# A change to a kernel

A Trainium2 kernel in Tile. Each change is traced through the code before it is run; then its result is given, and at the end why.

## The inputs

From the reference program:

~~~python
D_MODEL = 1024
BATCH = 1
SEQ = 256
DEPTH = 2
ROPE_THETA = 500000.0
NORM_EPS = 1e-6
Q_BLOCK = 128
MLA_HEADS = 8
MLA_NOPE_DIM = 64
MLA_ROPE_DIM = 32
MLA_QK_DIM = MLA_NOPE_DIM + MLA_ROPE_DIM
MLA_V_DIM = 64
MLA_Q_RANK = 384
MLA_KV_RANK = 256
CONV_CH = 512
CONV_WIDTH = 31
NSA_HEADS = 8
NSA_KV_GROUPS = 2
NSA_HEAD_DIM = 64
NSA_ROPE_DIM = NSA_HEAD_DIM // 4
NSA_N_BRANCH = 3
CMP_BLOCK = 32
CMP_STRIDE = 16
CMP_HIDDEN = 128
SLC_BLOCK = 64
SLC_TOP_N = 16
WINDOW = 512
NSA_Q_BLOCK = 64
FORCED_BLOCK_SCORE = 1e6
N_MIXERS = 3
D_FF = 4 * D_MODEL
IN_SPLITS = (
    MLA_Q_RANK,
    MLA_KV_RANK,
    MLA_ROPE_DIM,
    2 * CONV_CH,
    NSA_HEADS * NSA_HEAD_DIM,
    2 * NSA_N_BRANCH * NSA_KV_GROUPS * NSA_HEAD_DIM,
    NSA_N_BRANCH * NSA_HEADS,
    N_MIXERS * D_MODEL,
)
D_IN = sum(IN_SPLITS)
SPLIT_IDX = tuple(int(v) for v in np.cumsum(IN_SPLITS)[:-1])
kernel_name = "hybrid_mla_conformer_nsa_block"
~~~

The reference program's inputs, by name, type and shape:

~~~text
x: float32 [1, 256, 1024]
g_mix: float32 [2, 1024]
w_in: float32 [2, 1024, 6072]
g_cq: float32 [2, 384]
g_ckv: float32 [2, 256]
w_uq: float32 [2, 384, 768]
w_ukv: float32 [2, 256, 1024]
g_q_mla: float32 [2, 96]
g_k_mla: float32 [2, 96]
w_o_mla: float32 [2, 512, 1024]
b_glu: float32 [2, 1024]
w_dw: float32 [2, 31, 512]
b_dw: float32 [2, 512]
g_conv_ln: float32 [2, 512]
b_conv_ln: float32 [2, 512]
w_conv_out: float32 [2, 512, 1024]
b_conv_out: float32 [2, 1024]
pe_cmp_k: float32 [2, 32, 64]
pe_cmp_v: float32 [2, 32, 64]
w_cmp_k1: float32 [2, 2048, 128]
w_cmp_k2: float32 [2, 128, 64]
w_cmp_v1: float32 [2, 2048, 128]
w_cmp_v2: float32 [2, 128, 64]
g_q_nsa: float32 [2, 64]
g_k_nsa: float32 [2, 64]
w_o_nsa: float32 [2, 512, 1024]
w_out: float32 [2, 1024, 1024]
g_ffn: float32 [2, 1024]
w_ff1: float32 [2, 1024, 4096]
w_ff2: float32 [2, 4096, 1024]
~~~

## The kernel

This version passes the check below. Parts that the changes do not touch are left out, as marked.

~~~python
from contextlib import ExitStack
import numpy as np
import concourse.bass as bass
import concourse.tile as tile
from concourse import mybir
from concourse._compat import with_exitstack
F32 = mybir.dt.float32
R32 = mybir.dt.float32r
BF16 = mybir.dt.bfloat16
I32 = mybir.dt.int32
AF = mybir.ActivationFunctionType
ALU = mybir.AluOpType
AX = mybir.AxisListType
P = 128
D = 1024
T = 256
NB = T // P
DEPTH = 2
EPS = 1e-6
H = 8
QK = 96
RM = 32
RN = 16
DH = 64
FF = 4096
NCMP = 15
NEG = -1e30
_COLS = [("gffn", 8), ("gcq", 3), ("gckv", 2), ("bglu", 8), ("wdw", 124), ("bdw", 4),
         ("gln", 4), ("bln", 4), ("bco", 8), ("vq", 1), ("vk", 1), ("nq", 1), ("nk", 1),
         ("pek", 16), ("pev", 16), ("ck2", 64), ("cv2", 64)]
COL = {}
# ... lines 32 to 35 left out
NCOL = _o
_ROWS = [("qm", 32), ("qms", 32), ("km", 32), ("kms", 32), ("qn", 16), ("qns", 16), ("kn", 16), ("kns", 16)]
ROW = {}
# ... lines 39 to 42 left out
NROW = _o
_CST = [("ident", 128), ("cmask", 256), ("cosm", 64), ("sinm", 64), ("cosn", 32), ("sinn", 32),
        ("cosc", 16), ("sinc", 16), ("cmpm", 32), ("bdm", 8), ("sel4", 32)]
CST = {}
# ... lines 47 to 50 left out
NCST = _o
A_COLS = [312, 512, 512]
B_TILES = ([x for i in range(4) for x in (("ua", i), ("ug", i))]
           + [("cq", i) for i in range(3)] + [("ckv", i) for i in range(2)]
           + [("gt", i) for m in (2, 0, 1) for i in range(8 * m, 8 * m + 8)])
TAPS = (0, 4, 8, 12, 16, 20, 24, 28, 31)
TRACE = [("a",), ("a0",), ("a1",), ("glu", 0), ("a2",), ("glu", 1), ("glu", 2), ("qk", 0), ("qk", 1), ("glu", 3),
# ... lines 58 to 63 left out
URGENCY = [("mq", 0), ("mq", 1), ("qk", 0), ("a",), ("csc",), ("lr", 0), ("mk", 0), ("lr", 1), ("lr", 2), ("qk", 1),
# ... lines 65 to 68 left out
           ("wo", 2, 3), ("gt", 1, 2), ("wo", 2, 2), ("tap", 7), ("gt", 1, 3), ("wo", 0, 3), ("wo", 0, 0),
           ("wo", 0, 1), ("wo", 0, 2), ("wo", 1, 0), ("wo", 1, 1), ("wo", 1, 2), ("wo", 1, 3)]
PRIO = {s: i for i, s in enumerate(URGENCY)}
@with_exitstack
def trunk_kernel(ctx: ExitStack, tc: tile.TileContext, A, out, depth=DEPTH):
    nc = tc.nc
    cp = ctx.enter_context(tc.tile_pool(name="cp", bufs=1))
    lp = ctx.enter_context(tc.tile_pool(name="lp", bufs=2))
    wp = ctx.enter_context(tc.tile_pool(name="wp", bufs=3))
    ap_ = ctx.enter_context(tc.tile_pool(name="ap", bufs=1))
    sp = ctx.enter_context(tc.tile_pool(name="sp", bufs=2))
    pp = ctx.enter_context(tc.tile_pool(name="pp", bufs=1, space=bass.MemoryType.PSUM))
    def psum(tag, name):
        return pp.tile([P, 512], F32, tag=tag, name=name, bufs={"mm": 2, "at": 2, "pt": 2, "po": 1, "ch": 1}[tag])
    def stat(n, name, dt=F32):
        return sp.tile([P, n], dt, tag="st%d" % n, name=name, bufs=2 if n > 64 else 6)
    S2 = 5
    PA = 6
    RB = 4
    S1 = 5
    WB = 4
    BIG = 5
    mm = nc.tensor.matmul
    act = nc.scalar.activation
    tt = nc.vector.tensor_tensor
    ts = nc.vector.tensor_scalar
    stt = nc.vector.scalar_tensor_tensor
    cst = cp.tile([P, NCST], F32, name="cst")
    ident = cst[:, 0:P]
    x = cp.tile([P, NB, D], F32, name="x")
# ... lines 99 to 101 left out
    def C(n):
        o, w = CST[n]
        return cst[:, o:o + w]
    ones = cp.tile([P, P], F32, name="ones")
# ... lines 106 to 108 left out
    cosn = C("cosn").rearrange("p (b r) -> p b r", b=NB)
    sinn = C("sinn").rearrange("p (b r) -> p b r", b=NB)
    cmpm = C("cmpm").rearrange("p (b c) -> p b c", b=NB)
    def raw(src, n):
        r = wp.tile([P, 1024], F32, tag="raw", name="raw", bufs=RB)[:, :n]
        nc.sync.dma_start(out=r, in_=src)
        return r
    def piece(src, k, ring=0, half=0):
        n = src.shape[-1]
        r = raw(src, n)
        if ring == 0:
            hi = wp.tile([P, 1024], R32, tag="hi", name="hi", bufs=WB)[:, :n]
            lo = wp.tile([P, 1024], R32, tag="lo", name="lo", bufs=WB)[:, :n]
        else:
            if half == 0:
                ring2[0] = (ap_.tile([P, 2048], R32, tag="big", name="hi2", bufs=BIG),
                            ap_.tile([P, 2048], R32, tag="big", name="lo2", bufs=BIG))
            hi, lo = (t[:, half * 1024:half * 1024 + n] for t in ring2[0])
        act(hi, r, AF.Copy)
        tt(out=lo, in0=r, in1=hi.bitcast(F32), op=ALU.subtract)
        return tuple(t.rearrange("p (k n) -> p k n", k=k) for t in (hi, lo))
    ring2 = [None]
    def gemm_b(ps, wh, wl, ah, al, ks, first=True, last=True):
        n = len(ks)
        for i, (kw, ka) in enumerate(ks):
            mm(ps, lhsT=wh(kw), rhs=ah(ka), start=(first and i == 0), stop=False)
            mm(ps, lhsT=wh(kw), rhs=al(ka), start=False, stop=False)
            mm(ps, lhsT=wl(kw), rhs=ah(ka), start=False, stop=(last and i == n - 1))
    def gemm_a(ps, ah, al, wh, wl, ks, first=True, last=True):
        n = len(ks)
        for i, (kw, ka) in enumerate(ks):
            mm(ps, lhsT=ah(ka), rhs=wh(kw), start=(first and i == 0), stop=False)
            mm(ps, lhsT=ah(ka), rhs=wl(kw), start=False, stop=False)
            mm(ps, lhsT=al(ka), rhs=wh(kw), start=False, stop=(last and i == n - 1))
    def split(hi, lo, src):
        splits[0] = act(hi, src, AF.Copy)
        splits[1] = tt(out=lo, in0=src, in1=hi.bitcast(F32), op=ALU.subtract)
    def rsqrt(v, p, n, name):
        s = stat(n, name + "_s", I32)
        y = stat(n, name + "_y")
        h = stat(n, name + "_h")
        t = stat(n, name + "_t")
        s, y, h, t = s[:p], y[:p], h[:p], t[:p]
        ts(out=s, in0=v.bitcast(I32), scalar1=1, scalar2=None, op0=ALU.logical_shift_right)
        ts(out=h, in0=v, scalar1=-0.5, scalar2=None, op0=ALU.mult)
        ts(out=y.bitcast(I32), in0=s, scalar1=-1, scalar2=0x5f3759df, op0=ALU.mult, op1=ALU.add)
        for _ in range(3):
            if n == 1:
                ts(out=t, in0=y, scalar1=y, scalar2=h, op0=ALU.mult, op1=ALU.mult)
                ts(out=y, in0=t, scalar1=1.5, scalar2=y, op0=ALU.add, op1=ALU.mult)
            else:
                tt(out=t, in0=y, in1=y, op=ALU.mult)
                tt(out=t, in0=t, in1=h, op=ALU.mult)
                stt(out=y, in0=t, scalar=1.5, in1=y, op0=ALU.add, op1=ALU.mult)
        return y
    def transposed(src, b, g, hh, hl, name, c0):
        pt = psum("pt", name)
        for c in range(c0, c0 + 4):
            nc.tensor.transpose(pt[:, (c - c0) * P:(c - c0 + 1) * P], src[:, c * P:(c + 1) * P], ident)
        for c in range(c0, c0 + 4):
            pc = pt[:, (c - c0) * P:(c - c0 + 1) * P]
            hc = hh[:, c, b * P:(b + 1) * P]
            act(hc, pc, AF.Copy, scale=g[:, c:c + 1])
            stt(out=hl[:, c, b * P:(b + 1) * P], in0=pc, scalar=g[:, c:c + 1], in1=hc.bitcast(F32),
                op0=ALU.mult, op1=ALU.subtract)
    scaled = [None]
    splits = [None, None]
    tail_priority = [0]
    def normed(src, b, r, grow, hh, hl, name):
        for c0 in range(0, 8, 4):
            sl = slice(c0 * P, (c0 + 4) * P)
            xn = sp.tile([P, 512], F32, tag="s2", bufs=S2, name=name + "x")
            scaled[0] = stt(out=xn, in0=src[:, sl], scalar=r, in1=grow[:, sl], op0=ALU.mult, op1=ALU.mult)
            pt = psum("pt", name)
            for c in range(4):
                nc.tensor.transpose(pt[:, c * P:(c + 1) * P], xn[:, c * P:(c + 1) * P], ident)
            split(hh[:, c0:c0 + 4, b * P:(b + 1) * P], hl[:, c0:c0 + 4, b * P:(b + 1) * P],
                  pt.rearrange("p (c t) -> p c t", c=4))
    def sumsq_row(b, name, v):
        q = sp.tile([P, D // 2], F32, tag="s2", bufs=S2, name=name + "_q")
        s = stat(2, name + "_ss")
        for i in range(2):
            act(q, x[:, b, i * 512:(i + 1) * 512], AF.Square, accum_out=s[:, i:i + 1])
        tt(out=v, in0=s[:, 0:1], in1=s[:, 1:2], op=ALU.add)
        ts(out=v, in0=v, scalar1=1.0 / D, scalar2=EPS, op0=ALU.mult, op1=ALU.add)
        return v
    def bc(ap, shape):
        return ap.broadcast_to(shape)
    def rope(X, n, half, ct, st, name, eng=None):
        eng = eng or nc.vector
        p = X.shape[0]
        r = 2 * half
        a = sp.tile([P, n, r], F32, tag="ra%d" % (n * r), name=name + "_ra", bufs=2 if n * r > 64 else 1)[:p]
        c = sp.tile([P, n, r], F32, tag="rb%d" % (n * r), name=name + "_rb", bufs=2 if n * r > 64 else 1)[:p]
        ctb = bc(ct.rearrange("p (o r) -> p o r", o=1), [p, n, r])
        stb = bc(st.rearrange("p (o r) -> p o r", o=1), [p, n, r])
        eng.tensor_tensor(out=a, in0=X[:, :, 0:r], in1=ctb, op=ALU.mult)
        eng.tensor_tensor(out=c[:, :, 0:half], in0=X[:, :, half:r], in1=stb[:, :, 0:half], op=ALU.mult)
        eng.tensor_tensor(out=c[:, :, half:r], in0=X[:, :, 0:half], in1=stb[:, :, half:r], op=ALU.mult)
        eng.tensor_tensor(out=X[:, :, 0:r], in0=a, in1=c, op=ALU.add)
    def layer(l):
        last_layer = l == depth - 1
        cols = lp.tile([P, NCOL], F32, tag="cols", name="cols", bufs=1)
        rows = lp.tile([P, NROW], F32, tag="rows", name="rows", bufs=1)
        def K(n, i=None):
            o, w = COL[n]
            return cols[:, o:o + w] if i is None else cols[:, o + i:o + i + 1]
        def Rw(n):
            o, w = ROW[n]
            return rows[:, o:o + w]
        def s2(shape, name, dt=F32):
            return sp.tile(shape, dt, tag="s2", bufs=S2, name=name)
        def s1(name):
            return sp.tile([P, T], F32, tag="s1", bufs=S1, name=name)
        def pa(name, dt=F32):
            return sp.tile([P, 512], dt, tag="pa", bufs=PA, name=name)
        hB = lambda t: (lambda k: t[k] if isinstance(t, list) else t[:, k, :])
        hA = lambda t, b: (lambda k: t[:, k, b * P:(b + 1) * P])
        col = lambda ap: ap.rearrange("p (n o) -> p n o", o=1)
        hh = ap_.tile([P, 8, T], R32, tag="hh", name="hh", bufs=2)
        hl = ap_.tile([P, 8, T], R32, tag="hl", name="hl", bufs=2)
        grow = raw(bass.AP(tensor=A["gmix"].tensor, offset=A["gmix"].offset + l * D, ap=[[0, P], [1, D]]), D)
        vs = stat(2, "n1v")
        for b in range(NB):
            now = tc.cur_priority
            if l > 0 and b == 0:
                tc.cur_priority = tail_priority[0]
            normed(x[:, b], b, rsqrt(sumsq_row(b, "n1", vs[:, b:b + 1]), P, 1, "n1"), grow, hh, hl, "n1t")
            if b == 0:
                behind = (scaled[0], splits[0], splits[1])
            tc.cur_priority = now
        if l == 0:
            nc.sync.dma_start(out=cst[:, P:], in_=A["cst"][:, P:])
        nc.sync.dma_start(out=cols, in_=A["cols"][l])
        nc.sync.dma_start(out=rows, in_=A["rows"][l])
        def table(cs, sn, g, gs, nb, r, name):
            ct = lp.tile([P, nb, r], F32, tag=name + "c", name=name + "c", bufs=1)
            st = lp.tile([P, nb, r], F32, tag=name + "s", name=name + "s", bufs=1)
            for b in range(nb):
                nc.gpsimd.tensor_tensor(out=ct[:, b], in0=cs[:, b], in1=g, op=ALU.mult)
                nc.gpsimd.tensor_tensor(out=st[:, b], in0=sn[:, b], in1=gs, op=ALU.mult)
            return ct, st
# ... lines 251 to 253 left out
        tk_n = table(cosn, sinn, Rw("kn"), Rw("kns"), NB, RN, "tkn")
        tk_c = table(C("cosc").rearrange("p (b r) -> p b r", b=1), C("sinc").rearrange("p (b r) -> p b r", b=1),
                     Rw("kn"), Rw("kns"), 1, RN, "tkc")
        hv = lp.tile([P, 18], F32, tag="hv", name="hv", bufs=1)
# ... lines 258 to 260 left out
        def part_a(i):
            return ([psum(t, "psA%d" % i) for t in (("at", "at"), ("po", "ch"), ("at", "at"))[i]],
                    [piece(A["wA%d" % i][l, kp], 2, ring=int(i == 1), half=kp % 2) for kp in range(4)])
        def add_a(i, pw, b, kps=range(4)):
            for kp in kps:
                wh, wl = pw[1][kp]
                gemm_a(pw[0][b][:, :A_COLS[i]], hA(hh, b), hA(hl, b), lambda k: wh[:, k, :], lambda k: wl[:, k, :],
                       [(k, kp * 2 + k) for k in range(2)], first=(kp == 0), last=(kp == 3))
        def take(*names):
            ps = psum("mm", "psB")
            res = []
            for m, nm in enumerate(names):
                wh, wl = piece(A["wB"][l, B_TILES.index(nm)], 8)
                o = ps[:, m * T:(m + 1) * T]
                gemm_b(o, lambda k: wh[:, k, :], lambda k: wl[:, k, :], hB(hh), hB(hl), [(k, k) for k in range(8)])
                res.append((nm, o))
            return res, ps
        kr = ap_.tile([P, NB, 32], F32, tag="kr", name="kr")
        sg = ap_.tile([P, NB, 24], F32, tag="sg", name="sg")
        vsw = ap_.tile([P, NB, 2, P], F32, tag="vsw", name="vsw")
        nst = sp.tile([P, NB, 12], F32, tag="nst", name="nst", bufs=1)
        qS = ap_.tile([P, 8, T], R32, tag="qS", name="qS")
        kS = ap_.tile([P, 2, 4, T], R32, tag="kS", name="kS")
        kcv, qn = [], []
        ksw = nr = None
        pa01 = []
        def a_products():
            if l == 0:
                with tc.issue_after(behind[0].ins):
                    pa01.append(part_a(0))
            else:
                pa01.append(part_a(0))
            with tc.issue_after(behind[1].ins), tc.issue_after(behind[2].ins):
                pa01.append(part_a(1))
            for b in range(NB):
                for i in range(2):
                    add_a(i, pa01[i], b)
        def a_compressed():
            psA = pa01[0][0]
            for b in range(NB):
                kcv.append(s2([P, 4, 2, DH], "kcv"))
                act(kcv[b], bc(psA[b][:, 56:312].rearrange("p (x o d) -> p x o d", x=4, o=1), [P, 4, 2, DH]), AF.Copy)
                nc.vector.tensor_copy(kr[:, b, :], psA[b][:, 0:32])
                act(sg[:, b, :], psA[b][:, 32:56], AF.Tanh, scale=0.5)
            ts(out=sg, in0=sg, scalar1=0.5, scalar2=0.5, op0=ALU.mult, op1=ALU.add)
        def a_keys():
            nonlocal ksw
            psA = pa01[1][0]
            ksw = s2([P, NB, 4, DH], "ksw")
            for b in range(NB):
                pv = psA[b].rearrange("p (z v d) -> p z v d", z=2, v=2)
                act(ksw[:, b].rearrange("p (z g) d -> p z (g d)", z=2), pv[:, :, 0, :], AF.Copy)
                act(vsw[:, b], pv[:, :, 1, :], AF.Copy)
            sq = s2([P, NB, 4, DH], "nsqk")
            act(sq.rearrange("p b n d -> p (b n d)"), ksw.rearrange("p b n d -> p (b n d)"), AF.Square)
            nc.vector.tensor_reduce(out=nst[:, :, 8:12], in_=sq, axis=AX.X, op=ALU.add)
        def a_queries():
# ... lines 318 to 323 left out
            for b in range(NB):
# ... lines 325 to 329 left out
                nc.vector.tensor_reduce(out=nst[:, b, 0:8], in_=sq, axis=AX.X, op=ALU.add)
            nv = stat(24, "nv")
            ts(out=nv, in0=nst.rearrange("p b n -> p (b n)"), scalar1=1.0 / DH, scalar2=EPS, op0=ALU.mult, op1=ALU.add)
            nr = rsqrt(nv, P, 24, "nr").rearrange("p (b n) -> p b n", b=NB)
        def nsa_qk(b):
            tt(out=qn[b], in0=qn[b], in1=bc(col(nr[:, b, 0:8]), [P, 8, DH]), op=ALU.mult)
            tt(out=ksw[:, b], in0=ksw[:, b], in1=bc(col(nr[:, b, 8:12]), [P, 4, DH]), op=ALU.mult)
            rope(qn[b], 8, RN // 2, tq_n[0][:, b], tq_n[1][:, b], "rqn")
            rope(ksw[:, b], 4, RN // 2, tk_n[0][:, b], tk_n[1][:, b], "rkn")
            tc.cur_priority += (13000, -4000)[b]
            bs = slice(b * P, (b + 1) * P)
            kd = s2([P, 4, 2, DH], "kd")
            nc.gpsimd.tensor_copy(kd, bc(ksw[:, b].rearrange("p j (o d) -> p j o d", o=1), [P, 4, 2, DH]))
            pt = psum("pt", "qS_p")
            ptv = pt.rearrange("p (j t) -> p j t", j=4)
            for j in range(4):
                nc.tensor.transpose(ptv[:, j], qn[b][:, 2 * j:2 * j + 2].rearrange("p g d -> p (g d)"), ident)
            for g in range(2):
                gs, os = slice(DH * g, DH * g + DH), slice(DH - DH * g, 2 * DH - DH * g)
                qv = qS[:, g::2, bs]
                act(qv[gs], ptv[gs], AF.Copy, scale=hv[gs, 17:18])
                stt(out=qv[os], in0=ptv[gs], scalar=hv[gs, 17:18], in1=qv[gs].bitcast(F32), op0=ALU.mult, op1=ALU.subtract)
            pt = psum("pt", "kS_p")
            ptv = pt.rearrange("p (j t) -> p j t", j=4)
            for j in range(4):
                nc.tensor.transpose(ptv[:, j], kd[:, j].rearrange("p o d -> p (o d)"), ident)
            act(kS[:, 0, :, bs], ptv, AF.Copy, scale=K("nk"))
            stt(out=kS[:, 1, :, bs], in0=ptv, scalar=K("nk"), in1=kS[:, 0, :, bs].bitcast(F32),
                op0=ALU.mult, op1=ALU.subtract)
        kcS = ap_.tile([P, 2, 2, 16], R32, tag="kcS", name="kcS")
        vbd = ap_.tile([P, 4, 2, DH], F32, tag="vbd", name="vbd")
        PcT = ap_.tile([P, T], F32, tag="PcT", name="PcT")
        def compress_kv():
            KD = ap_.tile([P, 4, T], F32, tag="big", name="KD", bufs=BIG)
            for b in range(NB):
                pt = psum("ch", "KD_p")
                ptv = pt.rearrange("p (x t) -> p x t", x=4)
                for xg in range(4):
                    nc.tensor.transpose(ptv[:, xg], kcv[b][:, xg].rearrange("p o d -> p (o d)"), ident)
                act(KD[0:64, :, b * P:(b + 1) * P], ptv[0:64], AF.Copy)
                if b == 0:
                    act(KD[64:128, :, 0:P - 1], ptv[64:128, :, 1:P], AF.Copy)
                else:
                    act(KD[64:128, :, b * P - 1:(b + 1) * P - 1], ptv[64:128], AF.Copy)
            tc.cur_priority -= 3000
            for xi, (wn, pe, w2) in enumerate((("ck1", "pek", "ck2"), ("cv1", "pev", "cv2"))):
                G = s2([P, 16, 2, 16], "G")
                nc.gpsimd.memset(G.rearrange("p a g c -> p (a g c)"), 0.0)
                for ph in range(2):
                    src = KD[:, 2 * xi:2 * xi + 2, 16 * ph:16 * ph + 240].rearrange("p g (c a u) -> p a g c u", a=8, u=2)
                    for g in range(2):
                        tt(out=G[:, 8 * ph:8 * ph + 8, g, 0:NCMP], in0=src[:, :, g, :, 0],
                           in1=bc(col(K(pe)[:, 8 * ph:8 * ph + 8]), [P, 8, NCMP]), op=ALU.add)
                w1 = ap_.tile([P, 16, P], F32, tag="big", name="w1", bufs=BIG)
                for i in range(2):
                    nc.sync.dma_start(out=w1[:, 8 * i:8 * i + 8].rearrange("p k n -> p (k n)"), in_=A[wn][l, i])
                tc.cur_priority += 3000
                pq_ = psum("ch", "cmp0")
                for k in range(16):
                    mm(pq_[32 * (k % 4):32 * (k % 4) + 32, :P], lhsT=G[:, k].rearrange("p g c -> p (g c)"), rhs=w1[:, k, :],
                       start=(k < 4), stop=(k >= 12))
                hq = s1("hq")[:, :P]
# ... lines 392 to 399 left out
                if xi == 0:
                    mm(p2[:32, :DH], lhsT=s, rhs=K(w2), start=True, stop=True)
                    kx2 = sp.tile([P, 2, DH], F32, tag="kx", name="kx", bufs=1)[:32]
# ... lines 403 to 426 left out
        def compress_scores():
            pS = psum("ch", "cS")
            for b in range(NB):
                for n in range(8):
                    o = b * 256 + n * 32
                    mm(pS[:, o:o + 32], lhsT=qS[:, n, b * P:(b + 1) * P], rhs=kcS[:, n % 2].rearrange("p s c -> p (s c)"),
                       start=True, stop=True)
            Pc = s1("Pc").rearrange("p (b n c) -> p b n c", b=NB, c=16)
            pv = pS.rearrange("p (b n s c) -> p b n s c", b=NB, s=2, c=16)
            tt(out=Pc, in0=pv[:, :, :, 0], in1=bc(cmpm.rearrange("p b (o c) -> p b o c", o=1), [P, NB, 8, 16]), op=ALU.add)
            tt(out=Pc, in0=pv[:, :, :, 1], in1=Pc, op=ALU.add)
            Pcf = Pc.rearrange("p b n c -> p (b n) c")
# ... lines 439 to 445 left out
            ts(out=csm, in0=csm, scalar1=1e-30, scalar2=None, op0=ALU.max)
            crc = stat(16, "crc")
            nc.vector.reciprocal(crc, csm)
            sgv = sg.rearrange("p b (g j n) -> p b j g n", g=2, n=3)
            tc.cur_priority -= 10000
            for b in range(NB):
                cv = crc[:, b * 8:(b + 1) * 8].rearrange("p (j g) -> p j g", j=4)
                tt(out=cv, in0=cv, in1=sgv[:, b, :, :, 0], op=ALU.mult)
            tt(out=Pcf, in0=Pcf, in1=bc(col(crc), [P, 16, 16]), op=ALU.mult)
            pt = psum("ch", "PcT_p")
            for b in range(NB):
# ... lines 457 to 459 left out
        def softmax_unit(pS, n, gate, name):
            pv = pS.rearrange("p (z k) -> p z k", z=n)
            nm = stat(n, name + "m")
            Pt = pa(name + "P")
            Pv = Pt.rearrange("p (z k) -> p z k", z=n)
            sm = stat(n, name + "s")
            for z in range(n):
                nc.vector.tensor_tensor_reduce(out=Pv[:, z], in0=pv[:, z], in1=C("cmask")[:, 256 - 512 // n:], scale=-1.0, scalar=3e38,
                                               op0=ALU.add, op1=ALU.min, accum_out=nm[:, z:z + 1])
            for z in range(n):
                act(Pv[:, z], Pv[:, z], AF.Exp, scale=-1.0, bias=nm[:, z:z + 1], accum_out=sm[:, z:z + 1])
            rc = stat(n, name + "r")
            nc.vector.reciprocal(rc, sm)
            if gate is not None:
                rv = rc.rearrange("p (h z) -> p h z", z=2)
                tt(out=rv, in0=rv, in1=gate, op=ALU.mult)
            for z in range(n):
                act(Pv[:, z], Pv[:, z], AF.Copy, scale=rc[:, z:z + 1])
            now = tc.cur_priority
            tc.cur_priority += 2000
            pt = psum("pt", name + "T")
            for i in range(4):
                nc.tensor.transpose(pt[:, i * P:(i + 1) * P], Pt[:, i * P:(i + 1) * P], ident)
            PT = pa(name + "PT")
            act(PT, pt, AF.Copy)
            tc.cur_priority = now
            return PT
        sgh = sg.rearrange("p b (h n) -> p b h n", n=3)
        def nsa_attention(jp, o):
            po = psum("po", "nO")
            for b, js in ((0, (0, 1)), (1, (0,)), (1, (1,))):
# ... lines 491 to 494 left out
                for g in range(2):
                    for i, j in enumerate(js):
                        for s in range(2):
                            mm(pS[g].rearrange("p (h z k) -> p h z k", h=nj, z=2)[:, i],
                               lhsT=qS[:, 4 * jp + 2 * j + g, b * P:(b + 1) * P],
                               rhs=kS[:, s, g::2, 0:nk], start=(s == 0), stop=(s == 1))
                for g in range(2):
                    h0 = g * 4 + 2 * jp + js[0]
                    PTs.append(softmax_unit(pS[g], 2 * nj, sgh[:, b, h0:h0 + nj, 1:3], "n"))
                now = tc.cur_priority
                tc.cur_priority += 20000
                for i, j in enumerate(js):
                    for z in range(2):
                        for kb in range(b + 1):
# ... lines 509 to 519 left out
        def mla_attention(jp, o):
            po = psum("po", "mO")
            for b, hs in ((0, (0, 1, 2, 3)), (1, (0, 1)), (1, (2, 3))):
# ... lines 523 to 525 left out
                for i, hh_ in enumerate(hs):
                    h = 4 * jp + hh_
                    mm(pv[:, i], lhsT=qTm[:QK, h, b * P:(b + 1) * P], rhs=kTm[:QK, h, 0:nk], start=True, stop=True)
                PT = softmax_unit(pS, len(hs), None, "m")
                now = tc.cur_priority
                tc.cur_priority -= 6000
                for i0 in range(0, len(hs), 2):
                    for kb in range(b + 1):
                        for i in (i0, i0 + 1):
                            h = 4 * jp + hs[i]
                            gs = slice(64 * (h % 2), 64 * (h % 2) + 64)
                            c = (hs[i] // 2) * T + b * P
# ... lines 538 to 542 left out
        cq = ap_.tile([P, 5, T], F32, tag="cq", name="cq")
        sqs = []
        def low_rank(n):
            res, _ = take(*((("cq", 0),), (("cq", 1), ("cq", 2)), (("ckv", 0), ("ckv", 1)))[n])
            for (nm, i), o in res:
                act(cq[:, len(sqs)], o, AF.Copy, scale=K("gcq", i) if nm == "cq" else K("gckv", i))
                sq = s1("csq")
                act(sq, o, AF.Square)
                sqs.append(sq)
        def gemm32(ps, b, w, ks, c0, n):
            for i, k in enumerate(ks):
                mm(ps[:, :n], lhsT=cq[:, k, b * P:(b + 1) * P], rhs=w[i][:, c0:c0 + n], start=(i == 0), stop=(i == len(ks) - 1))
        cms = sp.tile([P, 4], F32, tag="cms", name="cms", bufs=1)
        rkv = None
        def low_rank_norm():
            nonlocal rkv
            pss = psum("ch", "css")
            for i0, i1, o in ((0, 3, 0), (3, 5, 2)):
                for b in range(NB):
                    for i in range(i0, i1):
                        mm(pss[:, o + b:o + b + 1], lhsT=sqs[i][:, b * P:(b + 1) * P], rhs=ones[:, 0:1],
                           start=(i == i0), stop=(i == i1 - 1))
            ts(out=cms[:, 0:2], in0=pss[:, 0:2], scalar1=EPS / 384, scalar2=EPS * EPS, op0=ALU.mult, op1=ALU.add)
            ts(out=cms[:, 2:4], in0=pss[:, 2:4], scalar1=1.0 / 256, scalar2=EPS, op0=ALU.mult, op1=ALU.add)
            rkv = rsqrt(cms[:, 2:4], P, 2, "rkv")
        krr = ap_.tile([P, NB, 32], F32, tag="krr", name="krr")
        kse = sp.tile([P, 2], F32, tag="kse", name="kse", bufs=1)
        qTm = kTm = Vm = None
        wq, wkv = [], []
        def rotary_keys():
            krs = stat(2, "krs")
            for b in range(NB):
                kq2 = stat(32, "krq")
                act(kq2, kr[:, b, :], AF.Square, accum_out=krs[:, b:b + 1])
                nc.gpsimd.tensor_copy(krr[:, b, :], kr[:, b, :])
                rope(krr[:, b:b + 1, :], 1, RM // 2, tk_m[0][:, b], tk_m[1][:, b], "rkr", nc.gpsimd)
            ts(out=kse, in0=krs, scalar1=1.0 / QK, scalar2=EPS, op0=ALU.mult, op1=ALU.add)
        def heads_T(xx, i, b, dst, vec, on_act):
            now = tc.cur_priority
            tc.cur_priority += 3000
            pt = psum("pt", "mT")
            ptv = pt.rearrange("p (h t) -> p h t", h=4)
            for h in range(4):
                nc.tensor.transpose(ptv[:QK, h], xx[:, h, :], ident)
            dv = dst[:QK, 4 * i:4 * i + 4, b * P:(b + 1) * P]
            if on_act:
                act(dv, ptv[:QK], AF.Copy, scale=vec[:QK])
            else:
                ts(out=dv, in0=ptv[:QK], scalar1=vec[:QK], scalar2=None, op0=ALU.mult)
            tc.cur_priority = now
        def mla_q(b):
            nonlocal qTm
            if b == 0:
                qTm = ap_.tile([P, H, T], F32, tag="big", name="qTm", bufs=BIG)
# ... lines 597 to 618 left out
        def mla_k(b):
            nonlocal kTm, Vm
            if b == 0:
                kTm = ap_.tile([P, H, T], F32, tag="big", name="kTm", bufs=BIG)
                Vm = ap_.tile([P, NB, 512], F32, tag="Vm", name="Vm")
                wkv.extend(raw(A["ukv"][l, k], 1024) for k in range(2))
            mst = stat(8, "mst")
            ps = psum("mm", "uk")
            gemm32(ps, b, wkv, range(3, 5), 0, 512)
            sq = s2([P, H, DH], "msk")
# ... lines 629 to 638 left out
            for i in range(2):
                rk = col(mr[:, 4 * i:4 * i + 4])
                xk = s2([P, 4, QK], "xk")
                tt(out=xk[:, :, RM:], in0=kn[:, 4 * i:4 * i + 4], in1=bc(rk, [P, 4, DH]), op=ALU.mult)
                tt(out=xk[:, :, :RM], in0=bc(krr[:, b:b + 1, :], [P, 4, RM]), in1=bc(rk, [P, 4, RM]), op=ALU.mult)
                heads_T(xk, i, b, kTm, K("vk"), True)
        upad = sp.tile([P, 4, T + 30], F32, tag="cv", name="upad", bufs=2)
        ca = sp.tile([P, 4, T], F32, tag="cv", name="ca", bufs=2)
        def glu(i):
            if i == 0:
                nc.gpsimd.memset(upad[:, :, 0:30], 0.0)
            res, _ = take(("ua", i), ("ug", i))
            a_, g_ = s1("ua"), s1("ug")
            act(a_, res[0][1], AF.Identity, scale=0.5, bias=hv[:, i:i + 1])
            act(g_, res[1][1], AF.Tanh, scale=0.5, bias=hv[:, 4 + i:5 + i])
            stt(out=upad[:, i, 30:], in0=g_, scalar=1.0, in1=a_, op0=ALU.add, op1=ALU.mult)
        def taps(k0, k1):
            for k in range(k0, k1):
                for i in range(4):
                    if k == 0:
                        act(ca[:, i], upad[:, i, 0:T], AF.Identity, scale=K("wdw", 31 * i), bias=K("bdw", i))
                    else:
                        stt(out=ca[:, i], in0=upad[:, i, k:k + T], scalar=K("wdw", 31 * i + k), in1=ca[:, i],
                            op0=ALU.mult, op1=ALU.add)
        yh = yl = None
        def conv_norm():
# ... lines 665 to 685 left out
            yh = sp.tile([P, 4, T], R32, tag="cv", name="yh", bufs=2)
# ... lines 687 to 696 left out
        def gates(m, i):
            if i == 0:
                gt[m] = ap_.tile([P, 8, T], F32, tag="big", name="gt", bufs=BIG)
            res, ps = take(("gt", 8 * m + 2 * i), ("gt", 8 * m + 2 * i + 1))
            act(gt[m][:, 2 * i:2 * i + 2], ps.rearrange("p (m t) -> p m t", m=2), AF.Tanh, scale=0.5)
        def w_o(wn, th_, tl_, ko, c2):
            wh, wl = piece(A[wn][l, c2], 4)
            ps = psum("mm", "wo")
            for u in range(2):
                gemm_b(ps[:, u * T:(u + 1) * T], lambda k: wh[:, k, u * P:(u + 1) * P],
                       lambda k: wl[:, k, u * P:(u + 1) * P], hB(th_), hB(tl_), [(k, k + ko) for k in range(4)])
            return ps
        def gslice(m, c2):
            return gt[m][:, 2 * c2:2 * c2 + 2].rearrange("p c t -> p (c t)")
        mh = ml = None
        done = [[] for _ in range(4)]
        def gated(m, c2):
# ... lines 714 to 725 left out
            if len(done[c2]) == 3:
                if mh is None:
                    mh = ap_.tile([P, 8, T], R32, tag="hh", name="mh", bufs=2)
                    ml = ap_.tile([P, 8, T], R32, tag="hl", name="ml", bufs=2)
                c = 2 * c2
                split(mh[:, c:c + 2].rearrange("p c t -> p (c t)"), ml[:, c:c + 2].rearrange("p c t -> p (c t)"), g)
        oh = ap_.tile([P, 8, T], R32, tag="hh", name="oh", bufs=2)
        ol = ap_.tile([P, 8, T], R32, tag="hl", name="ol", bufs=2)
# ... lines 734 to 741 left out
        tc.cur_priority = base + 1000 * len(TRACE)
        def acc_pass(po4, held, ah, al, nk, b, ns=(0, 1)):
            for kw, ka, wh, wl in held:
                for n in ns:
                    gemm_a(po4[b][n], hA(ah, b), hA(al, b), lambda k: wh[:, 0, n * 512:(n + 1) * 512],
                           lambda k: wl[:, 0, n * 512:(n + 1) * 512], [(0, ka)], first=(kw == 0), last=(kw == nk - 1))
        po4 = [[psum("at", "wo0"), psum("at", "wo1")], [psum("po", "wo2"), psum("ch", "wo3")]]
        held = [(k, k) + piece(A["w_out"][l, k], 1, ring=k // 4, half=k % 2) for k in range(8)]
        h2 = ap_.tile([P, 8, T], R32, tag="hh", name="h2", bufs=2)
        l2 = ap_.tile([P, 8, T], R32, tag="hl", name="l2", bufs=2)
# ... lines 752 to 761 left out
        NG = 16
        tail = 3
        def ff1(gi):
            ps = psum("mm", "ff1")
            ws = [piece(A["ff1"][l, 2 * gi + u], 8) for u in range(2)]
            for k0, k1 in ((0, 4), (4, 8)) if gi == 0 else ((0, 8),):
                for u in range(2):
                    wh, wl = ws[u]
                    gemm_b(ps[:, u * T:(u + 1) * T], lambda k: wh[:, k, :], lambda k: wl[:, k, :], hB(h2), hB(l2),
                           [(k, k) for k in range(k0, k1)], first=(k0 == 0 and (u == 0 or gi > 0)), last=(k1 == 8 and (u == 1 or gi > 0)))
            r = s2([P, 512], "r")
            act(r, ps, AF.Relu)
            rhf, rlf = pa("rh", R32), pa("rl", R32)
            act(rhf, r, AF.Square)
            stt(out=r, in0=ps, scalar=0.0, in1=r, op0=ALU.max, op1=ALU.mult)
            tt(out=rlf, in0=r, in1=rhf.bitcast(F32), op=ALU.subtract)
            return tuple(t.rearrange("p (c t) -> p c t", c=2) for t in (rhf, rlf))
        rs = [ff1(0)]
        r2 = []
        for b in range(NB):
            v = sumsq_row(b, "n2", stat(1, "n2_v"))
            rv = stat(1, "rv")
            nc.vector.reciprocal(rv, v)
            r2.append(rv)
        held = []
        for gi in range(NG):
            if gi + 1 < NG:
                rs.append(ff1(gi + 1))
            held.append([(2 * gi + u, u) + piece(A["ff2"][l, 2 * gi + u], 1, ring=int(gi < NG - tail + 2), half=u) for u in range(2)])
            if gi < NG - tail:
                for b in range(NB):
                    acc_pass(po4, held[gi], rs[gi][0], rs[gi][1], 2 * NG, b)
        for b in range(NB):
            if b == 1:
# ... lines 796 to 809 left out
def _lay(w, k, n):
    L, K_, N_ = w.shape
    return np.ascontiguousarray(w.reshape(L, k, P, N_ // n, n).transpose(0, 3, 2, 1, 4)).reshape(L, N_ // n, P, k * n)
def _rowsplit(w, k):
    L, K_, N_ = w.shape
    return np.ascontiguousarray(w.reshape(L, K_ // (P * k), k, P, N_).transpose(0, 1, 3, 2, 4)).reshape(L, K_ // (P * k), P, k * N_)
# ... lines 816 to 818 left out
    def put(n, a):
        o, w = CST[n]
        c[:, o:o + w] = np.asarray(a, f).reshape(P, w)
# ... lines 822 to 824 left out
    def rot(pos, rot_dim):
        half = rot_dim // 2
        inv = np.power(f(500000.0), -np.arange(half, dtype=f) * f(2.0 / rot_dim)).astype(f)
        ang = pos.astype(f)[..., None] * inv
        cs, sn = np.cos(ang).astype(f), np.sin(ang).astype(f)
        return np.concatenate([cs, cs], -1), np.concatenate([-sn, sn], -1)
# ... lines 831 to 846 left out
def _arrays(inp):
    f = {k: np.asarray(v) for k, v in inp.items()}
    L = DEPTH
# ... lines 850 to 870 left out
    cols = np.zeros((L, P, NCOL), np.float32)
    def put(n, v):
        o, wd = COL[n]
        cols[:, :, o:o + wd] = v
    def per(v):
        return v.reshape(L, -1, P).transpose(0, 2, 1)
# ... lines 877 to 893 left out
    rows = np.zeros((L, NROW), np.float32)
# ... lines 895 to 902 left out
def kernel(**inputs):
# ... lines 904 to 908 left out
    for n, v in host.items():
        arrays["in_%s_dram" % n] = v
        aps[n] = nc.dram_tensor("in_%s_dram" % n, v.shape, mybir.dt.from_np(v.dtype), kind="ExternalInput").ap()
    o = nc.dram_tensor("out_0_dram", (T, D), F32, kind="ExternalOutput").ap()
# ... lines 913 to 917 left out
~~~

## The check

Each version is built for the chip and then run in the instruction-level simulator with its race detector on. The run must end, and the outputs must be finite and agree with the reference within bounds. A version can fail by a data race, a semaphore race, a deadlock, NaN or inf, wrong values, a read of memory that it has not written, or a refusal by the build. The simulator fills memory that was never written with NaN and refuses most reads of bytes that still belong to an earlier tile. Tile gives a tile its slot at its first write; tiles of one tag take their slots in the order in which the code first writes them, while other ready work may be reordered; a deadlock over slots is found when the kernel is built.

## Change 1, to the kernel above

~~~diff
--- before.py
+++ after.py
@@ -69,6 +69,8 @@
            ("wo", 2, 3), ("gt", 1, 2), ("wo", 2, 2), ("tap", 7), ("gt", 1, 3), ("wo", 0, 3), ("wo", 0, 0),
            ("wo", 0, 1), ("wo", 0, 2), ("wo", 1, 0), ("wo", 1, 1), ("wo", 1, 2), ("wo", 1, 3)]
 PRIO = {s: i for i, s in enumerate(URGENCY)}
+OFF = {"qk0": 13000, "qk1": -4000, "ckv": -3000, "cmp": 3000, "csc": -10000, "nT": 2000, "mT": 2000, "nO": 20000,
+       "mO": -6000, "hT": 3000}
 @with_exitstack
 def trunk_kernel(ctx: ExitStack, tc: tile.TileContext, A, out, depth=DEPTH):
     nc = tc.nc
@@ -84,7 +86,7 @@
         return sp.tile([P, n], dt, tag="st%d" % n, name=name, bufs=2 if n > 64 else 6)
     S2 = 5
     PA = 6
-    RB = 4
+    RB = 9
     S1 = 5
     WB = 4
     BIG = 5
@@ -109,15 +111,20 @@
     cosn = C("cosn").rearrange("p (b r) -> p b r", b=NB)
     sinn = C("sinn").rearrange("p (b r) -> p b r", b=NB)
     cmpm = C("cmpm").rearrange("p (b c) -> p b c", b=NB)
+    def room(name, dt=F32):
+        return wp.tile([P, 1024], dt, tag="raw", name=name, bufs=RB)
     def raw(src, n):
-        r = wp.tile([P, 1024], F32, tag="raw", name="raw", bufs=RB)[:, :n]
+        r = room("raw")[:, :n]
         nc.sync.dma_start(out=r, in_=src)
         return r
+    ringgap = []
     def piece(src, k, ring=0, half=0):
         n = src.shape[-1]
         r = raw(src, n)
         if ring == 0:
             hi = wp.tile([P, 1024], R32, tag="hi", name="hi", bufs=WB)[:, :n]
+            if not ringgap:
+                ringgap.append(wp.tile([P, 64], F32, tag="gap6", name="gap6", bufs=1))
             lo = wp.tile([P, 1024], R32, tag="lo", name="lo", bufs=WB)[:, :n]
         else:
             if half == 0:
@@ -172,6 +179,7 @@
             stt(out=hl[:, c, b * P:(b + 1) * P], in0=pc, scalar=g[:, c:c + 1], in1=hc.bitcast(F32),
                 op0=ALU.mult, op1=ALU.subtract)
     scaled = [None]
+    gapped = []
     splits = [None, None]
     tail_priority = [0]
     def normed(src, b, r, grow, hh, hl, name):
@@ -185,6 +193,8 @@
             split(hh[:, c0:c0 + 4, b * P:(b + 1) * P], hl[:, c0:c0 + 4, b * P:(b + 1) * P],
                   pt.rearrange("p (c t) -> p c t", c=4))
     def sumsq_row(b, name, v):
+        if name == "n1" and not gapped:
+            gapped.append(sp.tile([P, 80], F32, tag="gap4", name="gap4", bufs=1))
         q = sp.tile([P, D // 2], F32, tag="s2", bufs=S2, name=name + "_q")
         s = stat(2, name + "_ss")
         for i in range(2):
@@ -208,8 +218,8 @@
         eng.tensor_tensor(out=X[:, :, 0:r], in0=a, in1=c, op=ALU.add)
     def layer(l):
         last_layer = l == depth - 1
-        cols = lp.tile([P, NCOL], F32, tag="cols", name="cols", bufs=1)
-        rows = lp.tile([P, NROW], F32, tag="rows", name="rows", bufs=1)
+        cols = lp.tile([P, NCOL], F32, tag="cols", name="cols", bufs=2)
+        rows = lp.tile([P, NROW], F32, tag="rows", name="rows", bufs=2)
         def K(n, i=None):
             o, w = COL[n]
             return cols[:, o:o + w] if i is None else cols[:, o + i:o + i + 1]
@@ -225,6 +235,8 @@
         hB = lambda t: (lambda k: t[k] if isinstance(t, list) else t[:, k, :])
         hA = lambda t, b: (lambda k: t[:, k, b * P:(b + 1) * P])
         col = lambda ap: ap.rearrange("p (n o) -> p n o", o=1)
+        if l == 0:
+            ap_.tile([P, 48], F32, tag="gap0", name="gap0")
         hh = ap_.tile([P, 8, T], R32, tag="hh", name="hh", bufs=2)
         hl = ap_.tile([P, 8, T], R32, tag="hl", name="hl", bufs=2)
         grow = raw(bass.AP(tensor=A["gmix"].tensor, offset=A["gmix"].offset + l * D, ap=[[0, P], [1, D]]), D)
@@ -275,12 +287,14 @@
                 gemm_b(o, lambda k: wh[:, k, :], lambda k: wl[:, k, :], hB(hh), hB(hl), [(k, k) for k in range(8)])
                 res.append((nm, o))
             return res, ps
+        if l == 0:
+            ap_.tile([P, 48], F32, tag="gap1", name="gap1")
         kr = ap_.tile([P, NB, 32], F32, tag="kr", name="kr")
         sg = ap_.tile([P, NB, 24], F32, tag="sg", name="sg")
+        nst = sp.tile([P, NB, 12], F32, tag="nst", name="nst", bufs=1)
         vsw = ap_.tile([P, NB, 2, P], F32, tag="vsw", name="vsw")
-        nst = sp.tile([P, NB, 12], F32, tag="nst", name="nst", bufs=1)
-        qS = ap_.tile([P, 8, T], R32, tag="qS", name="qS")
-        kS = ap_.tile([P, 2, 4, T], R32, tag="kS", name="kS")
+        qS = [room("qS", R32).rearrange("p (n t) -> p n t", n=4) for _ in range(2)]
+        kS = [room("kS", R32).rearrange("p (n t) -> p n t", n=4) for _ in range(2)]
         kcv, qn = [], []
         ksw = nr = None
         pa01 = []
@@ -333,28 +347,29 @@
             nr = rsqrt(nv, P, 24, "nr").rearrange("p (b n) -> p b n", b=NB)
         def nsa_qk(b):
             tt(out=qn[b], in0=qn[b], in1=bc(col(nr[:, b, 0:8]), [P, 8, DH]), op=ALU.mult)
-            tt(out=ksw[:, b], in0=ksw[:, b], in1=bc(col(nr[:, b, 8:12]), [P, 4, DH]), op=ALU.mult)
+            kd = s2([P, 4, 2, DH], "kd")
+            tt(out=kd, in0=bc(ksw[:, b].rearrange("p j (o d) -> p j o d", o=1), [P, 4, 2, DH]),
+               in1=bc(nr[:, b, 8:12].rearrange("p (j o d) -> p j o d", o=1, d=1), [P, 4, 2, DH]), op=ALU.mult)
             rope(qn[b], 8, RN // 2, tq_n[0][:, b], tq_n[1][:, b], "rqn")
-            rope(ksw[:, b], 4, RN // 2, tk_n[0][:, b], tk_n[1][:, b], "rkn")
-            tc.cur_priority += (13000, -4000)[b]
+            rope(kd.rearrange("p j o d -> p (j o) d"), 8, RN // 2, tk_n[0][:, b], tk_n[1][:, b], "rkn")
+            tc.cur_priority += OFF[("qk0", "qk1")[b]]
             bs = slice(b * P, (b + 1) * P)
-            kd = s2([P, 4, 2, DH], "kd")
-            nc.gpsimd.tensor_copy(kd, bc(ksw[:, b].rearrange("p j (o d) -> p j o d", o=1), [P, 4, 2, DH]))
             pt = psum("pt", "qS_p")
             ptv = pt.rearrange("p (j t) -> p j t", j=4)
             for j in range(4):
                 nc.tensor.transpose(ptv[:, j], qn[b][:, 2 * j:2 * j + 2].rearrange("p g d -> p (g d)"), ident)
             for g in range(2):
                 gs, os = slice(DH * g, DH * g + DH), slice(DH - DH * g, 2 * DH - DH * g)
-                qv = qS[:, g::2, bs]
-                act(qv[gs], ptv[gs], AF.Copy, scale=hv[gs, 17:18])
-                stt(out=qv[os], in0=ptv[gs], scalar=hv[gs, 17:18], in1=qv[gs].bitcast(F32), op0=ALU.mult, op1=ALU.subtract)
+                for i in range(2):
+                    qv = qS[i][:, g::2, bs]
+                    act(qv[gs], ptv[gs, 2 * i:2 * i + 2], AF.Copy, scale=hv[gs, 17:18])
+                    stt(out=qv[os], in0=ptv[gs, 2 * i:2 * i + 2], scalar=hv[gs, 17:18], in1=qv[gs].bitcast(F32), op0=ALU.mult, op1=ALU.subtract)
             pt = psum("pt", "kS_p")
             ptv = pt.rearrange("p (j t) -> p j t", j=4)
             for j in range(4):
                 nc.tensor.transpose(ptv[:, j], kd[:, j].rearrange("p o d -> p (o d)"), ident)
-            act(kS[:, 0, :, bs], ptv, AF.Copy, scale=K("nk"))
-            stt(out=kS[:, 1, :, bs], in0=ptv, scalar=K("nk"), in1=kS[:, 0, :, bs].bitcast(F32),
+            act(kS[0][:, :, bs], ptv, AF.Copy, scale=K("nk"))
+            stt(out=kS[1][:, :, bs], in0=ptv, scalar=K("nk"), in1=kS[0][:, :, bs].bitcast(F32),
                 op0=ALU.mult, op1=ALU.subtract)
         kcS = ap_.tile([P, 2, 2, 16], R32, tag="kcS", name="kcS")
         vbd = ap_.tile([P, 4, 2, DH], F32, tag="vbd", name="vbd")
@@ -371,7 +386,7 @@
                     act(KD[64:128, :, 0:P - 1], ptv[64:128, :, 1:P], AF.Copy)
                 else:
                     act(KD[64:128, :, b * P - 1:(b + 1) * P - 1], ptv[64:128], AF.Copy)
-            tc.cur_priority -= 3000
+            tc.cur_priority += OFF["ckv"]
             for xi, (wn, pe, w2) in enumerate((("ck1", "pek", "ck2"), ("cv1", "pev", "cv2"))):
                 G = s2([P, 16, 2, 16], "G")
                 nc.gpsimd.memset(G.rearrange("p a g c -> p (a g c)"), 0.0)
@@ -383,7 +398,7 @@
                 w1 = ap_.tile([P, 16, P], F32, tag="big", name="w1", bufs=BIG)
                 for i in range(2):
                     nc.sync.dma_start(out=w1[:, 8 * i:8 * i + 8].rearrange("p k n -> p (k n)"), in_=A[wn][l, i])
-                tc.cur_priority += 3000
+                tc.cur_priority += OFF["cmp"]
                 pq_ = psum("ch", "cmp0")
                 for k in range(16):
                     mm(pq_[32 * (k % 4):32 * (k % 4) + 32, :P], lhsT=G[:, k].rearrange("p g c -> p (g c)"), rhs=w1[:, k, :],
@@ -429,7 +444,7 @@
             for b in range(NB):
                 for n in range(8):
                     o = b * 256 + n * 32
-                    mm(pS[:, o:o + 32], lhsT=qS[:, n, b * P:(b + 1) * P], rhs=kcS[:, n % 2].rearrange("p s c -> p (s c)"),
+                    mm(pS[:, o:o + 32], lhsT=qS[n // 4][:, n % 4, b * P:(b + 1) * P], rhs=kcS[:, n % 2].rearrange("p s c -> p (s c)"),
                        start=True, stop=True)
             Pc = s1("Pc").rearrange("p (b n c) -> p b n c", b=NB, c=16)
             pv = pS.rearrange("p (b n s c) -> p b n s c", b=NB, s=2, c=16)
@@ -447,7 +462,7 @@
             crc = stat(16, "crc")
             nc.vector.reciprocal(crc, csm)
             sgv = sg.rearrange("p b (g j n) -> p b j g n", g=2, n=3)
-            tc.cur_priority -= 10000
+            tc.cur_priority += OFF["csc"]
             for b in range(NB):
                 cv = crc[:, b * 8:(b + 1) * 8].rearrange("p (j g) -> p j g", j=4)
                 tt(out=cv, in0=cv, in1=sgv[:, b, :, :, 0], op=ALU.mult)
@@ -476,7 +491,7 @@
             for z in range(n):
                 act(Pv[:, z], Pv[:, z], AF.Copy, scale=rc[:, z:z + 1])
             now = tc.cur_priority
-            tc.cur_priority += 2000
+            tc.cur_priority += OFF[name + "T"]
             pt = psum("pt", name + "T")
             for i in range(4):
                 nc.tensor.transpose(pt[:, i * P:(i + 1) * P], Pt[:, i * P:(i + 1) * P], ident)
@@ -496,13 +511,13 @@
                     for i, j in enumerate(js):
                         for s in range(2):
                             mm(pS[g].rearrange("p (h z k) -> p h z k", h=nj, z=2)[:, i],
-                               lhsT=qS[:, 4 * jp + 2 * j + g, b * P:(b + 1) * P],
-                               rhs=kS[:, s, g::2, 0:nk], start=(s == 0), stop=(s == 1))
+                               lhsT=qS[jp][:, 2 * j + g, b * P:(b + 1) * P],
+                               rhs=kS[s][:, g::2, 0:nk], start=(s == 0), stop=(s == 1))
                 for g in range(2):
                     h0 = g * 4 + 2 * jp + js[0]
                     PTs.append(softmax_unit(pS[g], 2 * nj, sgh[:, b, h0:h0 + nj, 1:3], "n"))
                 now = tc.cur_priority
-                tc.cur_priority += 20000
+                tc.cur_priority += OFF["nO"]
                 for i, j in enumerate(js):
                     for z in range(2):
                         for kb in range(b + 1):
@@ -528,7 +543,7 @@
                     mm(pv[:, i], lhsT=qTm[:QK, h, b * P:(b + 1) * P], rhs=kTm[:QK, h, 0:nk], start=True, stop=True)
                 PT = softmax_unit(pS, len(hs), None, "m")
                 now = tc.cur_priority
-                tc.cur_priority -= 6000
+                tc.cur_priority += OFF["mO"]
                 for i0 in range(0, len(hs), 2):
                     for kb in range(b + 1):
                         for i in (i0, i0 + 1):
@@ -579,7 +594,7 @@
             ts(out=kse, in0=krs, scalar1=1.0 / QK, scalar2=EPS, op0=ALU.mult, op1=ALU.add)
         def heads_T(xx, i, b, dst, vec, on_act):
             now = tc.cur_priority
-            tc.cur_priority += 3000
+            tc.cur_priority += OFF["hT"]
             pt = psum("pt", "mT")
             ptv = pt.rearrange("p (h t) -> p h t", h=4)
             for h in range(4):
@@ -620,7 +635,7 @@
             nonlocal kTm, Vm
             if b == 0:
                 kTm = ap_.tile([P, H, T], F32, tag="big", name="kTm", bufs=BIG)
-                Vm = ap_.tile([P, NB, 512], F32, tag="Vm", name="Vm")
+                Vm = room("Vm").rearrange("p (b n) -> p b n", b=NB)
                 wkv.extend(raw(A["ukv"][l, k], 1024) for k in range(2))
             mst = stat(8, "mst")
             ps = psum("mm", "uk")
@@ -642,7 +657,9 @@
                 tt(out=xk[:, :, RM:], in0=kn[:, 4 * i:4 * i + 4], in1=bc(rk, [P, 4, DH]), op=ALU.mult)
                 tt(out=xk[:, :, :RM], in0=bc(krr[:, b:b + 1, :], [P, 4, RM]), in1=bc(rk, [P, 4, RM]), op=ALU.mult)
                 heads_T(xk, i, b, kTm, K("vk"), True)
-        upad = sp.tile([P, 4, T + 30], F32, tag="cv", name="upad", bufs=2)
+        if l == 0:
+            sp.tile([P, 40], F32, tag="gap3", name="gap3", bufs=1)
+        upad = sp.tile([P, 4, T + 32], F32, tag="cv", name="upad", bufs=2)
         ca = sp.tile([P, 4, T], F32, tag="cv", name="ca", bufs=2)
         def glu(i):
             if i == 0:
@@ -651,7 +668,7 @@
             a_, g_ = s1("ua"), s1("ug")
             act(a_, res[0][1], AF.Identity, scale=0.5, bias=hv[:, i:i + 1])
             act(g_, res[1][1], AF.Tanh, scale=0.5, bias=hv[:, 4 + i:5 + i])
-            stt(out=upad[:, i, 30:], in0=g_, scalar=1.0, in1=a_, op0=ALU.add, op1=ALU.mult)
+            stt(out=upad[:, i, 30:T + 30], in0=g_, scalar=1.0, in1=a_, op0=ALU.add, op1=ALU.mult)
         def taps(k0, k1):
             for k in range(k0, k1):
                 for i in range(4):
@@ -778,16 +795,16 @@
             return tuple(t.rearrange("p (c t) -> p c t", c=2) for t in (rhf, rlf))
         rs = [ff1(0)]
         r2 = []
-        for b in range(NB):
-            v = sumsq_row(b, "n2", stat(1, "n2_v"))
-            rv = stat(1, "rv")
-            nc.vector.reciprocal(rv, v)
-            r2.append(rv)
         held = []
         for gi in range(NG):
             if gi + 1 < NG:
                 rs.append(ff1(gi + 1))
             held.append([(2 * gi + u, u) + piece(A["ff2"][l, 2 * gi + u], 1, ring=int(gi < NG - tail + 2), half=u) for u in range(2)])
+            if gi in (4, 6):
+                v = sumsq_row(len(r2), "n2", stat(1, "n2_v"))
+                rv = sp.tile([P, 1], F32, tag="rv", name="rv", bufs=2)
+                nc.vector.reciprocal(rv, v)
+                r2.append(rv)
             if gi < NG - tail:
                 for b in range(NB):
                     acc_pass(po4, held[gi], rs[gi][0], rs[gi][1], 2 * NG, b)
~~~

### Trace

1. Hunks in order.
- `OFF` dict: replaces literal priority offsets.
- `RB` 4 to 9; `room()` allocates tag "raw" `[P,1024]`, bufs 9.
- Gap tiles gap6, gap4, gap0, gap1, gap3: allocated, never written or read.
- `cols`, `rows`: bufs 1 to 2.
- `qS`, `kS`: two R32 tiles each, now in tag "raw"; `Vm` as well.
- `nsa_qk`: `kd` written by a VectorE multiply, rope on `kd` with n=8, GpSimd copy removed; qS evacuation split by `i`.
- Readers of qS and kS in `compress_scores` and `nsa_attention` re-indexed.
- `upad` widened to T+32; glu writes `30:T+30`.
- The n2 statistics move into the ff loop at gi 4 and 6; `rv` gets its own tag, bufs 2.

2. Priorities. `OFF` holds 13000, -4000, -3000, 3000, -10000, 20000, -6000, 3000, equal to the old literals. `OFF[name + "T"]` is reached with "n" and "m", and keys "nT" and "mT" exist. No offset changes.

3. SBUF, bytes per partition. Added: raw 5×4096 = 20480. Removed: qS 8×256×4 = 8192, kS 8192, Vm 2×512×4 = 4096, total 20480, so these cancel. NCOL = 8+3+2+8+124+4+4+4+8+4+16+16+64+64 = 329, one more copy 1316. NROW = 192, 768 more. Gaps: 256+320+192+192+160 = 1120 at most. `upad` grows 4576 to 4608, twice: 64. Rope of keys moves from tags ra64/rb64 to ra128/rb128 (8×16), already used by "rqn" with bufs 2. Net growth is about 3.3 KiB. The base total needs tiles in left-out lines and cannot be formed.

4. qS indices. Old head index 2j+g for `ptv[:, j]`; new `qS[i][:, g::2]` holds n = g, g+2 for j = 2i, 2i+1, so global index 4i+2(j−2i)+g = 2j+g. Shapes: `qv[gs]` [64,2,128] against `ptv[gs, 2i:2i+2]` [64,2,128]. g=0 writes hi to partitions 0:64 and lo to 64:128; g=1 the reverse; all four n, both halves of t over b=0,1. Readers: `qS[n // 4][:, n % 4]` at n=5 gives qS[1][:,1], global 5; `qS[jp][:, 2*j+g]` equals 4jp+2j+g. `kS[s][:, g::2, 0:nk]` matches the old `kS[:, s, g::2]`. The split `stt` has one PSUM input and one SBUF tensor input starting with its scalar at `gs`. Values agree.

5. `kd`. The multiply reads `ksw[:, b]` broadcast over o and `nr` broadcast over o and d; three free dims each, both SBUF from partition 0, on VectorE. `ksw` is written in `a_keys`, `nr` in `a_queries`. Rope over `(j o)` applies the same table to both copies, so `kd` equals the old result. `ksw` is no longer normalised in place; no printed line reads it afterwards. The removed GpSimd copy carried only the ksw-to-kd dependency, now a VectorE read.

6. Does the earlier `kd` exhaust tag "s2" (5 slots)? `rope` uses ra/rb tags and the transposes use "pt"; no s2 tile is first written between the old and new position, so the s2 write order is unchanged. `kd` for b=0 now precedes the rope of `qn[0]` on VectorE, while `qn[0]` stays live until its transposes. Live then: kcv[0], kcv[1], ksw, and qn[0], qn[1] if `a_queries` takes them from s2; that allocation is left out. In that case kcv[0] frees only after `compress_kv` transposes it. Those use PSUM "ch", which `low_rank_norm` takes between `a_keys` and `compress_kv`, and a "big" slot. Ready work may be reordered, but that alone does not show that the slot can free. Possible pressure, no certain cycle.

7. Tag "raw", 9 slots. First-write order in a layer: grow, weight pieces, then at ("qk",0) qS[0], qS[1], kS[0], kS[1], later wq, wkv (2), Vm. Long-lived: 4 + Vm = 5, leaving 9−5 = 4, the old RB. Does anything allocated later block the release of the five? qS and kS release after `nsa_attention`, whose printed lines need no raw tile. Vm releases after `mla_attention`. Streaming pieces release after `act(hi, r…)` and `tt(out=lo…)`, as with four slots before. wq and wkv use the same slots; wkv needs 2, and wq's count is left out. The dtype differs (R32 against F32) but both are 4 bytes, 4096 per slot.

8. New ordering constraint. Raw tiles coded after ("qk",0), such as `glu(3)` pieces, now take slots only after qS[0] is first written. qS[0] depends on `nr`, from `a_queries` via `part_a(2)`, coded earlier. It also needs a "pt" bank and `hv`. None depends on a later raw DMA. Likewise Vm's first write depends on wkv, written earlier in tag order, and an "mm" bank. A later `take` allocates "mm" after that bank in tag order, so it cannot hold a slot ahead. The write of Vm is left out. The effect is a stall of prefetch, without a cycle in the printed lines.

9. Coverage of reused slots. A raw slot holds earlier weights, so any unwritten read would be refused. At b=0, nk covers keys 0:128 or more; whichever, the writes of qS and kS for both b are coded earlier, as ("qk",0) and ("qk",1) precede in TRACE. Each tile's 1024 elements are fully written: 4×256. Layer 1 allocates fresh tiles and rewrites them completely.

10. `upad`. Memset covers 0:30, glu 30:286. Taps read `k:k+T`, k ≤ 30, ending at 286. Columns 286:288 are never read. The explicit slice keeps width 256 against `g_`.

11. Moved n2 statistics. At gi=4 `len(r2)` = 0, at gi=6 it is 1; both blocks are computed before the final `for b` loop, since gi reaches 15. `x` is not written in the printed ff loop, so the values match. `rv` has two slots for two live tiles; layer 1 waits for layer 0's readers at its end, which do not depend on layer 1. `q` takes an s2 slot beside `r` tiles that release after the `tt` into `rlf`; five slots suffice. Square and Relu interleave on ScalarE with dependencies tracked by tile. `v` in st1 frees at the reciprocal.

12. Gap tiles. They have no accessor, so they are never read; a slot comes at first write. No printed line yields a fault from them, and the Trainium skill does not say how a builder treats an unused tile.

13. Weighing. Indices, values and coverage close in steps 4, 5, 9–11. No fault is certain. Possible, in rank: a slot deadlock in "raw" or "s2" (steps 6–8), then lack of space from about 3.3 KiB. The riskiest new access is qS, kS and Vm living in the weight ring; `RB = 9` closes it by leaving four streaming slots. The version is expected to pass.

Verdict before the run: it passes the check (chance of passing: 70 in 100).

### Result

The version was refused by the build.

~~~text
ValueError: Not enough space for pool "sp" with 42 kb per partition, max_allocated=0 in MemoryType.SB. There was 39.28125 kb per partition left
  Pool allocated at kernel.py:81
  line 931, in kernel: trunk_kernel(tc, aps, o)
~~~

## Trying a fix

The build lays out pools before running anything. Pool "sp", the last SBUF pool opened, asks for 42 kb, with 39.28125 kb left beside it: 2.71875 kb, or 2784 bytes per partition, too much. Step 3 counted the growth without the base. The five raw slots cancel against qS, kS and Vm. Not cancelled are the second cols (1316 bytes) and rows (768) and the gap tiles (256+320+192+192+160 = 1120), which hold space without any accessor. A repair must supply at least 2784 bytes without touching slots that hold live data. Removing gaps gives 1120, one rows buffer 768, and single ra128 and rb128 buffers, used by "rqn", 2×512 = 1024: together 2912. Cutting RB, S1 or PA would risk deadlock, since five sqs tiles and six rh/rl tiles can be live.

~~~diff
--- before.py
+++ after.py
@@ -118,5 +118,4 @@
         nc.sync.dma_start(out=r, in_=src)
         return r
-    ringgap = []
     def piece(src, k, ring=0, half=0):
         n = src.shape[-1]
@@ -124,6 +123,4 @@
         if ring == 0:
             hi = wp.tile([P, 1024], R32, tag="hi", name="hi", bufs=WB)[:, :n]
-            if not ringgap:
-                ringgap.append(wp.tile([P, 64], F32, tag="gap6", name="gap6", bufs=1))
             lo = wp.tile([P, 1024], R32, tag="lo", name="lo", bufs=WB)[:, :n]
         else:
@@ -180,5 +177,4 @@
                 op0=ALU.mult, op1=ALU.subtract)
     scaled = [None]
-    gapped = []
     splits = [None, None]
     tail_priority = [0]
@@ -194,6 +190,4 @@
                   pt.rearrange("p (c t) -> p c t", c=4))
     def sumsq_row(b, name, v):
-        if name == "n1" and not gapped:
-            gapped.append(sp.tile([P, 80], F32, tag="gap4", name="gap4", bufs=1))
         q = sp.tile([P, D // 2], F32, tag="s2", bufs=S2, name=name + "_q")
         s = stat(2, name + "_ss")
@@ -209,6 +203,6 @@
         p = X.shape[0]
         r = 2 * half
-        a = sp.tile([P, n, r], F32, tag="ra%d" % (n * r), name=name + "_ra", bufs=2 if n * r > 64 else 1)[:p]
-        c = sp.tile([P, n, r], F32, tag="rb%d" % (n * r), name=name + "_rb", bufs=2 if n * r > 64 else 1)[:p]
+        a = sp.tile([P, n, r], F32, tag="ra%d" % (n * r), name=name + "_ra", bufs=1)[:p]
+        c = sp.tile([P, n, r], F32, tag="rb%d" % (n * r), name=name + "_rb", bufs=1)[:p]
         ctb = bc(ct.rearrange("p (o r) -> p o r", o=1), [p, n, r])
         stb = bc(st.rearrange("p (o r) -> p o r", o=1), [p, n, r])
@@ -220,5 +214,5 @@
         last_layer = l == depth - 1
         cols = lp.tile([P, NCOL], F32, tag="cols", name="cols", bufs=2)
-        rows = lp.tile([P, NROW], F32, tag="rows", name="rows", bufs=2)
+        rows = lp.tile([P, NROW], F32, tag="rows", name="rows", bufs=1)
         def K(n, i=None):
             o, w = COL[n]
@@ -236,6 +230,4 @@
         hA = lambda t, b: (lambda k: t[:, k, b * P:(b + 1) * P])
         col = lambda ap: ap.rearrange("p (n o) -> p n o", o=1)
-        if l == 0:
-            ap_.tile([P, 48], F32, tag="gap0", name="gap0")
         hh = ap_.tile([P, 8, T], R32, tag="hh", name="hh", bufs=2)
         hl = ap_.tile([P, 8, T], R32, tag="hl", name="hl", bufs=2)
@@ -288,6 +280,4 @@
                 res.append((nm, o))
             return res, ps
-        if l == 0:
-            ap_.tile([P, 48], F32, tag="gap1", name="gap1")
         kr = ap_.tile([P, NB, 32], F32, tag="kr", name="kr")
         sg = ap_.tile([P, NB, 24], F32, tag="sg", name="sg")
@@ -658,6 +648,4 @@
                 tt(out=xk[:, :, :RM], in0=bc(krr[:, b:b + 1, :], [P, 4, RM]), in1=bc(rk, [P, 4, RM]), op=ALU.mult)
                 heads_T(xk, i, b, kTm, K("vk"), True)
-        if l == 0:
-            sp.tile([P, 40], F32, tag="gap3", name="gap3", bufs=1)
         upad = sp.tile([P, 4, T + 32], F32, tag="cv", name="upad", bufs=2)
         ca = sp.tile([P, 4, T], F32, tag="cv", name="ca", bufs=2)
~~~

The patch frees 2912 bytes against 2784, a margin of 128, if the gap tiles were all counted. Each rope releases a and c at its own final add, which needs nothing from a later rope, so one buffer adds no cycle. rows returns to the count that passed; cols stays double. The first run stopped at layout, so a deadlock in "raw" or "s2", or a race, may still be hidden, and that lowers the odds. Chance of passing: 66 in 100.

The patched version passed the check.

The run confirms that 2912 freed bytes suffice, and no second fault shows; the patched version was not run on a chip. The patch cures the fault. Without the gaps the printed savings are 1792, too few, so the unwritten tiles likely count. It gives up the padding, the second `rows` buffer and the overlap of two ropes; `cols` stays doubled. The single rope buffers, not tested alone, also bind any wider left-out rope.

## Why change 1 failed

The deciding rule is that all SBUF pools open at the same time must fit together in one partition, about 208 KiB usable by the Trainium skill's "SBUF — State Buffer". A buffer counts in full whether or not it is used: without the gaps the growth is at most about 2.2 KiB, less than the 2784 bytes missing, and the earlier kernel fitted, so the gaps were counted.

Besides the items in the try, the wider `upad` adds 64 bytes and `rv` likely 64, while ra64/rb64 likely free 512. With `cols` padded to a multiple of 32 bytes, 1344, the net is about 2848, so the earlier kernel likely had some 64 bytes spare, and that margin alone protected it.

On a chip. The build refuses this version, so no program exists and nothing reaches a chip.

The trace in hindsight. Step 3 reached "Net growth is about 3.3 KiB", then stopped with "The base total needs tiles in left-out lines and cannot be formed." A lower bound could be formed from printed tiles of the earlier kernel: `wp` 48 KiB, "big" 40, hh/hl 32, `qS`/`kS`/`Vm` 20, "pa" 12, "s2" 10, "cv" 8.9, `x` 8, `cq` 5 and "s1" 5 give about 189. The smaller tiles likely bring it close to the 208, so that a growth of about 2.8 KiB goes past it. The same step noted the move off ra64/rb64 but did not subtract its likely 512 bytes.

Step 12, "No printed line yields a fault from them", overlooked that the gaps consume space. Step 13 ranked space below a slot deadlock in "raw" or "s2". The patched version keeps `RB = 9` and `S2 = 5` and passes, so that deadlock does not occur there.

To carry over. When a change adds even a few KiB of SBUF (a second buffer, padding tiles that are never written, a wider tile), sum size × bufs over every printed tag of the pools open at the same time as a lower bound and compare it with the roughly 208 KiB usable per partition before forecasting a build.
